# A change to a kernel

A Trainium2 kernel in Tile. Each change is traced through the code before it is run; then its result is given, and at the end why.

## The inputs

From the reference program:

~~~python
D_MODEL = 1024
BATCH = 1
SEQ = 256
DEPTH = 2
GRID_W = 64
CTX_LEN = 256
Q_BLOCK = 128
ROPE_THETA = 10000.0
EPS = 1e-6
N_MOD = 6
MLA_HEADS = 8
MLA_NOPE = 64
MLA_ROPE = 32
MLA_V = 64
MLA_Q_RANK = 384
MLA_KV_RANK = 256
POOL_WINDOWS = (2, 4, 8, 16)
POOL_WIDTH = 512
POOL_GROUP = POOL_WIDTH // len(POOL_WINDOWS)
MIX0_IN = MLA_Q_RANK + MLA_KV_RANK + MLA_ROPE + POOL_WIDTH
MIX0_OUT = MLA_HEADS * MLA_V + POOL_WIDTH
GQA_HEADS = 8
GQA_KV_HEADS = 2
GQA_HEAD_DIM = 128
GQA_GROUP = GQA_HEADS // GQA_KV_HEADS
GQA_Q_W = GQA_HEADS * GQA_HEAD_DIM
GQA_KV_W = GQA_KV_HEADS * GQA_HEAD_DIM
D_FF = 2816
CONV_W = 3
N_EVEN = (DEPTH + 1) // 2
N_ODD = DEPTH // 2
DEPTH_2 = 1
DA_HEADS = 8
DA_HEAD_DIM = 64
DA_V_DIM = 2 * DA_HEAD_DIM
DA_QK_W = DA_HEADS * 2 * DA_HEAD_DIM
DA_V_W = DA_HEADS * DA_V_DIM
DIL_PAIRS = ((128, 1), (512, 4), (2048, 16))
DIL_HEADS_PER_GROUP = 4
DIL_HEADS = DIL_HEADS_PER_GROUP * len(DIL_PAIRS)
DIL_HEAD_DIM = 64
DIL_W = DIL_HEADS * DIL_HEAD_DIM
def setup_inputs(seed=0):
    out = dict(first_inputs(seed))
    for name, value in second_inputs(seed + 1).items():
        if name != "x":
            out[name + "_2"] = value
    return out
def setup_inputs(seed=0):
    import zlib
    import numpy as np
    out = dict(_drawn_inputs(seed))
    spreads = {}
    factors = {'mla_g_q': 8.0,
     'mla_g_kv': 2.669,
     'gqa_g_q': 8.0,
     'gqa_g_k': 8.0,
     'ffn_conv_b': 3.477,
     'lambda_q1_2': 29.016,
     'lambda_k1_2': 56.424,
     'lambda_q2_2': 200.0,
     'lambda_k2_2': 3.51,
     'g_post_ffn2_2': 3.256}
    for name, (base, spread) in spreads.items():
        noise = np.random.default_rng([zlib.crc32(name.encode()), seed]).standard_normal(out[name].shape)
        drawn = base * np.exp(spread * noise) if base else spread * noise
        out[name] = __import__('jax').numpy.asarray(drawn.astype(out[name].dtype))
    for name, factor in factors.items():
        out[name] = (out[name] * factor).astype(out[name].dtype)
    return out
~~~

## The kernel

This version passes the check below. Parts that the changes do not touch are left out, as marked.

~~~python
import math
from contextlib import ExitStack
import numpy as np
import concourse.bass as bass
import concourse.tile as tile
from concourse import mybir
F32 = mybir.dt.float32
F32R = mybir.dt.float32r
I32 = mybir.dt.int32
AF = mybir.ActivationFunctionType
ALU = mybir.AluOpType
AX = mybir.AxisListType
PSUM = bass.MemoryType.PSUM
P = 128
D = 1024
T = 256
KD = D // P
FF = 2816
KF = FF // P
HF = KF // 2
EPS = 1e-6
NEG = -1e30
LAMBDA_INIT = 0.8 - 0.6 * math.exp(-0.3 * 0)
EXP_MAX = 87.0
VECS = [
    ("conv_w", 2 * 3 * KF),
    ("conv_b", 2 * KF),
    ("g_q", 3),
    ("g_kv", 2),
    ("pool_s", 4),
# ... lines 31 to 40 left out
VOFF = {}
# ... lines 42 to 45 left out
NVEC = _o
CONSTS = [("cos_a", 64), ("sin_a", 64), ("cos_c", 256), ("sin_c", 256), ("inv", 8), ("edge", 32),
          ("gq", 128), ("gk", 128)]
COFF = {}
# ... lines 50 to 53 left out
NCONST = _o
MOD_GROUPS = []
# ... lines 56 to 59 left out
TWO_PI_PARTS_BIG = (6.25, 0.033203125, -1.7821788787841797e-05)
TWO_PI_PARTS_BIG += (2 * math.pi - sum(TWO_PI_PARTS_BIG),)
class Root:
    def __init__(self, name, shape, dtype, cls):
        self.name, self.shape, self.dtype, self.cls = name, tuple(shape), dtype, cls
        n = int(np.prod(shape[1:]))
        self.ix = np.arange(n, dtype=np.int32).reshape(shape[1:])
        self.writes, self.reads, self.lastpe = [], [], None
        self.first, self.last, self.left = None, None, 0
        self.tile, self.slot = None, None
# ... lines 70 to 82 left out
class View:
    def __init__(self, root, chain=(), parts=(0, P), ix=None):
        self.root, self.chain, self.parts = root, chain, parts
        self.ix = root.ix if ix is None else ix
    def _next(self, step, parts=None, ix=None):
        return View(self.root, self.chain + (step,), parts or self.parts, self.ix if ix is None else ix)
    def __getitem__(self, key):
        key = key if isinstance(key, tuple) else (key,)
        a, b, _ = key[0].indices(self.parts[1] - self.parts[0])
        p0 = self.parts[0]
        return self._next(("get", key), (p0 + a, p0 + b), self.ix[key[1:]])
# ... lines 94 to 106 left out
    def to_broadcast(self, shape):
        return self._next(("broadcast", shape), ix=np.broadcast_to(self.ix, shape[1:]))
    def bitcast(self, dtype):
        return self._next(("bitcast", dtype))
    def ap(self):
        a = self.root.tile
        for step in self.chain:
            if step[0] == "get":
                a = a[step[1]]
            elif step[0] == "rearrange":
                a = a.rearrange(step[1], **step[2])
            elif step[0] == "broadcast":
                a = a.to_broadcast(step[1])
            else:
                a = a.bitcast(step[1])
        return a
# ... lines 123 to 126 left out
    def __init__(self, program, name):
        self.program, self.name = program, name
    def __getattr__(self, method):
        return lambda *a, **k: self.program.record(self.name, method, a, k)
class Program:
    ENGINES = ("tensor", "scalar", "vector", "gpsimd", "sync")
    LATENCY = {"tensor": 200.0, "scalar": 150.0, "vector": 150.0, "gpsimd": 80.0, "sync": 100.0}
    TO_TENSOR = 110.0
    TICK, WARM = 3410.0, 3060
    DMA_LATENCY = 2000.0
    DMA_RATE = 330.0
    def __init__(self):
        self.ops, self.shift = [], 0
        for e in self.ENGINES:
            setattr(self, e, Engine(self, e))
    def tile(self, shape, dtype, cls, name):
        return View(Root(name, shape, dtype, cls))
    @staticmethod
    def region(v):
        return (v.parts[0], v.parts[1], int(v.ix.min()), int(v.ix.max()))
    @staticmethod
    def overlap(a, b):
        return a[0] < b[1] and b[0] < a[1] and a[2] <= b[3] and b[2] <= a[3]
# ... lines 150 to 228 left out
    def nbytes(self, op):
        v = op.kw["out"] if isinstance(op.kw["out"], View) else op.kw["in_"]
        return (v.parts[1] - v.parts[0]) * v.ix.size * 4
    def schedule(self, capacity):
        import heapq
        ops = self.ops
        N = len(ops)
# ... lines 236 to 241 left out
        live = {c: np.zeros(N + 1, np.int32) for c in capacity}
# ... lines 243 to 255 left out
        front = 0
# ... lines 257 to 260 left out
        while len(order) < N:
# ... lines 262 to 313 left out
            done[i] = True
            moved = False
            while done[front]:
                front += 1
                moved = True
            for u in op.users:
                u.n -= 1
                lat = self.LATENCY[e] + (self.TO_TENSOR if u.engine == "tensor" else 0.0)
                u.ready = max(u.ready, op.end + (lat if u.engine != e or e == "sync" else 0.0))
                if u.n == 0:
                    heapq.heappush(pending[u.engine], (u.ready, u.prio, u.index))
            for r in op.roots:
                r.left -= 1
                if r.left == 0 and r.cls in capacity:
                    free[r.cls].append((op.end + self.LATENCY[e], r.slot))
                    moved = True
            if moved:
                for c, b in blocked.items():
                    for _ in range(min(6, len(b))):
                        p, j = heapq.heappop(b)
                        heapq.heappush(pending[ops[j].engine], (t, p, j))
        order.sort(key=lambda o: (o.start, o.index))
        self.order = order
        return max(o.end for o in order)
    def trace(self, nc, make):
        res = lambda a: a.ap() if isinstance(a, View) else a
        for op in self.order:
            for r in op.roots:
                if r.tile is None:
                    r.tile = make(r)
            getattr(getattr(nc, op.engine), op.method)(*[res(a) for a in op.args],
                                                       **{k: res(v) for k, v in op.kw.items()})
class Net:
    SLOTS = {"act": 32, "raw": 4, "tmp": 7, "row": 6, "small": 24, "psum": 8}
    def __init__(self, ctx, tc, ap, probe=None):
        self.ctx, self.tc, self.ap, self.probe = ctx, tc, ap, probe
        self.nc = Program()
        self.n = 0
    def trace(self):
        tc = self.tc
        model = self.nc.schedule(self.SLOTS)
        pools = {c: self.ctx.enter_context(tc.tile_pool(name=c, bufs=1, **({"space": PSUM} if c == "psum" else {})))
                 for c in ["const", *self.SLOTS]}
        size = {"act": 1024, "raw": 2048, "tmp": 512, "small": 16, "row": 256, "psum": 512}
        def make(r):
            if r.cls == "const":
                return pools["const"].tile(list(r.shape), r.dtype, name=r.name)
            assert int(np.prod(r.shape[1:])) == size[r.cls], r.name
            return pools[r.cls].tile(list(r.shape), r.dtype, tag=f"{r.cls}{r.slot}", name=r.name)
# ... lines 363 to 365 left out
    def nm(self, s):
        self.n += 1
        return f"{s}_{self.n}"
    def const(self, shape, name, dtype=F32):
        return self.nc.tile(shape, dtype, "const", name)
    def act(self, s="act"):
        return self.nc.tile([P, 2, 512], F32R, "act", self.nm(s))
    def actf(self, s="actf"):
        return self.nc.tile([P, 1024], F32, "act", self.nm(s))
    def tmp(self, n=512, s="tmp"):
        return self.nc.tile([P, 512], F32, "tmp", self.nm(s))[:, :n]
    def small(self, n=4):
        return self.nc.tile([P, 16], F32, "small", self.nm("small"))[:, :n]
    def row(self, s="row"):
        return self.nc.tile([P, T], F32, "row", self.nm(s))
    def ps(self, s="ps"):
        return self.nc.tile([P, 512], F32, "psum", self.nm(s))
    def raw(self, name, i, n):
        t = self.nc.tile([P, 2048], F32, "raw", self.nm("raw"))
        self.nc.sync.dma_start(out=t[:, :n], in_=self.ap[name][i, :, :n])
        return t
    def weights(self, name, i, n, unit=256):
        nc = self.nc
        r = self.raw(name, i, n)
        step = 1024 // unit * unit
        parts = []
        for c0 in range(0, n, step):
            m = min(n, c0 + step) - c0
            hi = nc.tile([P, 1024], F32R, "act", self.nm("whi"))
            lo = nc.tile([P, 1024], F32R, "act", self.nm("wlo"))
            nc.scalar.activation(hi[:, :m], r[:, c0:c0 + m], AF.Copy)
            nc.vector.tensor_tensor(lo[:, :m], r[:, c0:c0 + m], hi.bitcast(F32)[:, :m], op=ALU.subtract)
            parts.append((hi, lo))
        return step, parts
    def mm3(self, out, l, r, start, stop):
        mm = self.nc.tensor.matmul
        mm(out, lhsT=l[0], rhs=r[0], start=start, stop=False)
        mm(out, lhsT=l[0], rhs=r[1], start=False, stop=False)
        mm(out, lhsT=l[1], rhs=r[0], start=False, stop=stop)
    def split(self, dst, src, scale=None, bias=None):
        nc = self.nc
        hi, lo = dst
        if scale is None and bias is None:
            nc.scalar.activation(hi, src, AF.Copy)
            nc.vector.tensor_tensor(lo, src, hi.bitcast(F32), op=ALU.subtract)
        elif bias is None:
            nc.scalar.activation(hi, src, AF.Identity, scale=scale)
            nc.vector.scalar_tensor_tensor(lo, src, scale, hi.bitcast(F32), op0=ALU.mult, op1=ALU.subtract)
        else:
            nc.scalar.activation(hi, src, AF.Identity, bias=bias)
            nc.vector.scalar_tensor_tensor(lo, src, bias, hi.bitcast(F32), op0=ALU.add, op1=ALU.subtract)
    def rsqrt(self, src, mul, add, n):
        v = self.small(n)
        self.nc.vector.tensor_scalar(v, src, mul, add, op0=ALU.mult, op1=ALU.add)
        return self.pow_half(v, n)
    def pow_half(self, v, n):
        r = self.small(n)
        self.nc.gpsimd.tensor_tensor(r, v, self.mhalf.to_broadcast([P, n]), op=ALU.pow)
        return r
    def vec(self, name, i):
        o = VOFF[name] + i
        return self.vecs[:, o:o + 1]
    def con(self, name, n=None):
        o = COFF[name]
        return self.consts[:, o:o + (n or dict(CONSTS)[name])]
    def colsum(self, acc, n=2):
        ps = self.ps("sum")
        for j in range(n):
            self.nc.tensor.matmul(ps[:, j:j + 1], lhsT=acc[:, j * P:(j + 1) * P], rhs=self.ones[:, 0:1],
                                  start=True, stop=True)
        return ps[:, 0:n]
    def rows(self, r, n=2):
        ps = self.ps("rows")
        for j in range(n):
            self.nc.tensor.matmul(ps[:, j * P:(j + 1) * P], lhsT=r[:, j:j + 1].to_broadcast([P, P]),
                                  rhs=self.ident, start=True, stop=True)
        return ps[:, :n * P]
    def sq_add(self, acc, src, first, scale=None):
        nc = self.nc
        if first:
            kw = {} if scale is None else {"scale": scale}
            nc.scalar.activation(acc, src, AF.Square, **kw)
        else:
            t = self.tmp(T, "sq")
            kw = {} if scale is None else {"scale": scale}
            nc.scalar.activation(t, src, AF.Square, **kw)
            nc.vector.tensor_tensor(acc, acc, t, op=ALU.add)
    def show(self, name, src):
        if self.probe and name in self.probe:
            self.nc.sync.dma_start(out=self.probe[name], in_=src)
    def setup(self):
# ... lines 457 to 478 left out
        nc.sync.dma_start(out=self.lamv, in_=ap["lamv"])
    def mod_group(self, layer, g):
        nc = self.nc
        ps = self.ps("mod")
        for half in range(2):
            r = self.raw("wmod", (layer * 12 + g) * 2 + half, 2048)
            for kk in range(4):
                k = half * 4 + kk
                for q in range(4):
                    nc.tensor.matmul(ps[32 * q:32 * q + 32, :P], lhsT=self.sc[:, k, :],
                                     rhs=r[:, kk * 512 + q * P:kk * 512 + (q + 1) * P],
                                     start=(k == 0), stop=(k == KD - 1))
        sb = self.tmp(P, "modsb")
        nc.scalar.activation(sb, ps[:, :P], AF.Copy)
        pt = self.ps("modt")
        nc.tensor.transpose(pt[:, :P], sb, self.ident)
        src = pt[:, :P].rearrange("p (q r) -> p q r", q=4)
        o = VOFF["bmod"] + layer * 48
        for q, c in enumerate(MOD_GROUPS[g]):
            nc.vector.tensor_scalar(self.mods[:, layer, c, :], src[:, q, 0:2], self.vecs[:, o + c:o + c + 1],
                                    1.0 if c // KD in (1, 4) else 0.0, op0=ALU.add, op1=ALU.add)
    def mod(self, layer, piece, k, s):
        return self.mods[:, layer, piece * KD + k, s:s + 1]
    def xs(self, k, s):
        return self.X[s][:, k, :]
    def norm_rows(self, acc):
        rb = self.row("rb")
        self.nc.scalar.activation(rb, self.rows(self.rsqrt(self.colsum(acc), 1.0 / D, EPS, 2)), AF.Copy)
        return rb
    def modulated(self, layer, piece, s, k, h, rb):
        t = self.tmp(T, "h")
        self.nc.vector.scalar_tensor_tensor(t, self.xs(k, s), self.mod(layer, piece + 1, k, s), rb,
                                            op0=ALU.mult, op1=ALU.mult)
        d = h[k][:, :, s * T:(s + 1) * T]
        self.split((d[:, 0], d[:, 1]), t, bias=self.mod(layer, piece, k, s))
    def modnorm(self, layer, piece, s, h, acc):
        rb = self.norm_rows(acc)
        for k in range(KD):
            self.modulated(layer, piece, s, k, h, rb)
    def hl(self, t, a, b):
        return t[:, 0, a:b], t[:, 1, a:b]
    def whl(self, w, a, b):
        step, parts = w
        hi, lo = parts[a // step]
        o = a // step * step
        return hi[:, a - o:b - o], lo[:, a - o:b - o]
    def softmax_t(self, scores, n, scale_eng=None):
        nc = self.nc
        m = self.small(1)
        nc.vector.tensor_reduce(m, scores, axis=AX.X, op=ALU.max, negate=True)
        e = self.tmp(n, "e")
        l = self.small(1)
        nc.scalar.activation(e, scores, AF.Exp, bias=m, accum_out=l)
        r = self.small(1)
        nc.vector.reciprocal(r, l)
        nc.vector.tensor_scalar(e, e, r, None, op0=ALU.mult)
        return e
# ... lines 536 to 538 left out
        for c0 in range(0, nk, 2):
# ... lines 540 to 549 left out
    def rope_pairs(self, dst, x, cos, sin, shape):
        nc = self.nc
        h, n = shape
        t = self.tmp(h * n, "rope").rearrange("p (h n) -> p h n", h=h)
        nc.vector.tensor_tensor(t[:, :, 0::2], x[:, :, 1::2], sin[:, :, 0::2], op=ALU.mult)
        nc.vector.tensor_tensor(t[:, :, 1::2], x[:, :, 0::2], sin[:, :, 1::2], op=ALU.mult)
        nc.vector.tensor_tensor(dst, x, cos, op=ALU.mult)
        nc.vector.tensor_tensor(dst, dst, t, op=ALU.add)
    def layer0_mixer(self, acc):
# ... lines 559 to 617 left out
        PAD = 8
        NP = T + 2 * PAD
# ... lines 620 to 668 left out
        vt = {}
# ... lines 670 to 704 left out
        for hd in range(8):
# ... lines 706 to 718 left out
            for s in range(2):
                k0, nk = (0, 4) if s == 0 else (T, 2)
                es = []
                for j in range(2):
                    pscore = self.ps("s")
                    q0 = s * T + j * P
                    self.mm3(pscore[:, :nk * P], (qT[:96, 0, q0:q0 + P], qT[:96, 1, q0:q0 + P]),
                             (kT[:96, 0, k0:512], kT[:96, 1, k0:512]), True, True)
                    es.append(self.softmax_t(pscore[:, :nk * P], nk * P))
                pT = self.transposed(es, nk)
                for c in range(nk):
                    kc = c + (2 if s else 0)
                    va = vt[kc // 2, kc % 2]
                    self.mm3(po[:64, s * T:(s + 1) * T], (va[:, 0, hd * 64:(hd + 1) * 64], va[:, 1, hd * 64:(hd + 1) * 64]),
                             self.hl(pT[c // 2], (c % 2) * T, (c % 2 + 1) * T), c == 0, c == nk - 1)
            if hd % 2 == 0:
                att.append(self.act("att"))
            p0 = (hd % 2) * 64
            self.split((att[-1][p0:p0 + 64, 0], att[-1][p0:p0 + 64, 1]), po[:64])
            self.mod_group(0, 4 + hd)
        for i in range(4):
            self.show(f"att_{i}", att[i].bitcast(F32)[:, 0, :])
        src = att + pool_out
        acc2 = [self.acc(s) for s in range(2)]
        for b in range(4):
            w = self.weights("wout0", b, 2048)
            for mm in range(2):
                m = b * 2 + mm
                ps = self.ps("out")
                for k in range(KD):
                    self.mm3(ps, self.whl(w, k * 256 + mm * P, k * 256 + (mm + 1) * P), self.hl(src[k], 0, 512),
                             k == 0, k == KD - 1)
                for s in range(2):
                    self.residual(0, 2, m, s, ps[:, s * T:(s + 1) * T], acc2[s])
        return acc2
    def acc(self, s):
        return self.row("acc")
    def edge_lo(self, g):
        return (1 << g) - 1
    def residual(self, layer, piece, m, s, ps, acc):
        nc = self.nc
        nc.vector.scalar_tensor_tensor(self.xs(m, s), ps, self.mod(layer, piece, m, s), self.xs(m, s),
                                       op0=ALU.mult, op1=ALU.add)
        if acc is not None:
            self.sq_add(acc, self.xs(m, s), m == 0)
    def conv_act(self, layer, i, pg, pu, n, dst):
        nc = self.nc
        cw = lambda tap: self.vec("conv_w", (layer * 3 + tap) * KF + i)
        c = self.tmp(n, "conv")
        nc.scalar.activation(c, pg, AF.Identity, scale=cw(1), bias=self.vec("conv_b", layer * KF + i))
        c3, g3 = (t.rearrange("p (s n) -> p s n", n=T) for t in (c, pg))
        nc.vector.scalar_tensor_tensor(c3[:, :, 1:T], g3[:, :, 0:T - 1], cw(0), c3[:, :, 1:T],
                                       op0=ALU.mult, op1=ALU.add)
        nc.vector.scalar_tensor_tensor(c3[:, :, 0:T - 1], g3[:, :, 1:T], cw(2), c3[:, :, 0:T - 1],
                                       op0=ALU.mult, op1=ALU.add)
        nc.scalar.activation(c, c, AF.Silu)
        nc.vector.tensor_tensor(c, c, pu, op=ALU.mult)
        self.split(dst, c)
    def layer0_ffn(self, acc):
        h = [self.act("h") for _ in range(KD)]
        for s in range(2):
            self.modnorm(0, 3, s, h, acc[s])
        acc2 = [self.acc(s) for s in range(2)]
        for half in range(2):
            mid = []
            for i in range(half * HF, (half + 1) * HF):
                w = self.weights("wup0", i, 2048)
                pg, pu = self.ps("g"), self.ps("u")
                for k in range(KD):
                    r = self.hl(h[k], 0, 512)
                    self.mm3(pg, self.whl(w, k * 256, k * 256 + P), r, k == 0, k == KD - 1)
                for k in range(KD):
                    r = self.hl(h[k], 0, 512)
                    self.mm3(pu, self.whl(w, k * 256 + P, (k + 1) * 256), r, k == 0, k == KD - 1)
                a = self.act("mid")
                self.conv_act(0, i, pg, pu, 512, (a[:, 0], a[:, 1]))
                mid.append(a)
            for m in range(KD):
                w = self.weights("wdn0", half * KD + m, HF * P, P)
                ps = self.ps("dn")
                for k in range(HF):
                    self.mm3(ps, self.whl(w, k * P, (k + 1) * P), self.hl(mid[k], 0, 512), k == 0, k == HF - 1)
                for s in range(2):
                    self.residual(0, 5, m, s, ps[:, s * T:(s + 1) * T], acc2[s] if half else None)
        return acc2
    def headnorm(self, ps, gain, j, rope, mul, add):
        nc = self.nc
        ss = self.small(2)
        for hd in range(2):
            junk = self.tmp(P, "junk")
            nc.scalar.activation(junk, ps[:, hd * P:(hd + 1) * P], AF.Square, accum_out=ss[:, hd:hd + 1])
        r = self.rsqrt(ss, mul, add, 2)
        q = self.tmp(T, "q")
        for hd in range(2):
            nc.vector.scalar_tensor_tensor(q[:, hd * P:(hd + 1) * P], ps[:, hd * P:(hd + 1) * P], r[:, hd:hd + 1],
                                           self.con(gain), op0=ALU.mult, op1=ALU.mult)
        if not rope:
            return q
        o = self.tmp(T, "qr")
        v = lambda t: t.rearrange("p (h n) -> p h n", h=2)
        tab = lambda n: (self.con(n)[:, j * P:(j + 1) * P].rearrange("p (h n) -> p h n", h=1)
                         .to_broadcast([P, 2, P]))
        self.rope_pairs(v(o), v(q), tab("cos_c"), tab("sin_c"), (2, P))
        return o
    def tok_mm(self, h, j, s, w, n, kk=None):
        ps = self.ps("tm")
        for k in range(KD):
            self.mm3(ps[:, :n], self.hl(h[k], s * T + j * P, s * T + (j + 1) * P),
                     self.whl(w, k * n, (k + 1) * n), k == 0, k == KD - 1)
        return ps[:, :n]
    def layer1(self, acc):
        nc = self.nc
        h = [self.act("h") for _ in range(KD)]
        for s in (1, 0):
            self.modnorm(1, 0, s, h, acc[s])
        kT = [self.act("kT") for _ in range(2)]
        w = self.weights("win1", 0, 2048)
        for s in (1, 0):
            ks = []
            for j in range(2):
                ps = self.tok_mm(h, j, s, w, 256)
                ks.append(self.headnorm(ps, "gk", j, s == 0, 1.0 / P, EPS))
            pt = self.ps("kT")
            for hd in range(2):
                for j in range(2):
                    nc.tensor.transpose(pt[:, hd * T + j * P:hd * T + (j + 1) * P], ks[j][:, hd * P:(hd + 1) * P],
                                        self.ident)
            for hd in range(2):
                d = kT[hd][:, :, s * T:(s + 1) * T]
                self.split((d[:, 0], d[:, 1]), pt[:, hd * T:(hd + 1) * T])
        w = self.weights("win1", 1, 2048)
        vt = {}
        for s in (1, 0):
            a = self.act("v")
            for j in range(2):
                ps = self.tok_mm(h, j, s, w, 256)
                self.split(self.hl(a, j * T, (j + 1) * T), ps)
            vt[s] = a
        att = []
        for b in range(4):
            w = self.weights("win1", 2 + b, 2048)
            qs = []
            for j in range(2):
                ps = self.tok_mm(h, j, 0, w, 256)
                qs.append(self.headnorm(ps, "gq", j, True, 1.0, P * EPS))
            pt = self.ps("qT")
            for hd in range(2):
                for j in range(2):
                    nc.tensor.transpose(pt[:, hd * T + j * P:hd * T + (j + 1) * P], qs[j][:, hd * P:(hd + 1) * P],
                                        self.ident)
            qT = self.act("qT")
            self.split((qT[:, 0], qT[:, 1]), pt)
            a = self.act("att")
            for hd in range(2):
                kv = (b * 2 + hd) // 4
                es = []
                for j in range(2):
                    pscore = self.ps("s")
                    self.mm3(pscore, self.hl(qT, hd * T + j * P, hd * T + (j + 1) * P), self.hl(kT[kv], 0, 512),
                             True, True)
                    es.append(self.softmax_t(pscore, 512))
                pT = self.transposed(es, 4)
                po = self.ps("o")
                for c in range(4):
                    va = vt[c // 2]
                    o = (c % 2) * T + kv * P
                    self.mm3(po[:, :T], self.hl(va, o, o + P), self.hl(pT[c // 2], (c % 2) * T, (c % 2 + 1) * T),
                             c == 0, c == 3)
                self.split(self.hl(a, hd * T, (hd + 1) * T), po[:, :T])
                self.mod_group(1, 4 + b * 2 + hd)
            att.append(a)
        acc2 = self.acc(0)
        for b in range(4):
            w = self.weights("wout1", b, 2048)
            for mm in range(2):
                m = b * 2 + mm
                ps = self.ps("out")
                for k in range(KD):
                    self.mm3(ps[:, :T], self.whl(w, k * 256 + mm * P, k * 256 + (mm + 1) * P), self.pair(att, k),
                             k == 0, k == KD - 1)
                self.residual(1, 2, m, 0, ps[:, :T], acc2)
        return acc2
    def pair(self, tiles, k):
        return self.hl(tiles[k // 2], (k % 2) * T, (k % 2 + 1) * T)
    def ffn256(self, up, dn, rhs, act_fn, out_fn):
        mid = [self.act("mid") for _ in range(HF)]
        for i in range(KF):
            w = self.weights(up, i, 2048)
            pg, pu = self.ps("g")[:, :T], self.ps("u")[:, :T]
            for k in range(KD):
                self.mm3(pg, self.whl(w, k * 256, k * 256 + P), rhs(k), k == 0, k == KD - 1)
            for k in range(KD):
                self.mm3(pu, self.whl(w, k * 256 + P, (k + 1) * 256), rhs(k), k == 0, k == KD - 1)
            act_fn(i, pg, pu, self.pair(mid, i))
        for m in range(KD):
            ps = self.ps("dn")[:, :T]
            for half in range(2):
                w = self.weights(dn, m * 2 + half, HF * P, P)
                for kk in range(HF):
                    k = half * HF + kk
                    self.mm3(ps, self.whl(w, kk * P, (kk + 1) * P), self.pair(mid, k), k == 0, k == KF - 1)
            out_fn(m, ps)
    def layer1_ffn(self, acc):
        nc = self.nc
        h = [self.act("h") for _ in range(KD // 2)]
        rb = self.norm_rows(acc)
        for k in range(KD):
            t = self.tmp(T, "h")
            nc.vector.scalar_tensor_tensor(t, self.xs(k, 0), self.mod(1, 4, k, 0), rb, op0=ALU.mult, op1=ALU.mult)
            self.split(self.pair(h, k), t, bias=self.mod(1, 3, k, 0))
        a1, a2 = self.acc(0), self.acc(1)
        a = [self.act("a") for _ in range(KD // 2)]
        gfp = self.const([P, KD], "gfp")
        o1, o2 = VOFF["g_final"], VOFF["pre1"]
        nc.vector.tensor_tensor(gfp, self.vecs[:, o1:o1 + KD], self.vecs[:, o2:o2 + KD], op=ALU.mult)
        def out(m, ps):
            self.residual(1, 5, m, 0, ps, a1)
            self.split(self.pair(a, m), self.xs(m, 0), scale=gfp[:, m:m + 1])
            self.sq_add(a2, self.xs(m, 0), m == 0, scale=self.vec("g_final", m))
        self.ffn256("wup1", "wdn1", lambda k: self.pair(h, k),
                    lambda i, pg, pu, d: self.conv_act(1, i, pg, pu, T, d), out)
        s1, s2 = self.colsum(a1), self.colsum(a2)
        r1 = self.rsqrt(s1, 1.0 / D, EPS, 2)
        v = self.small(2)
        nc.vector.tensor_tensor(v, s2, r1, op=ALU.mult)
        nc.vector.tensor_tensor(v, v, r1, op=ALU.mult)
        r2 = self.rsqrt(v, 1.0 / D, EPS, 2)
        r12 = self.small(2)
        nc.vector.tensor_tensor(r12, r1, r2, op=ALU.mult)
        rr = self.row("rr")
        nc.scalar.activation(rr, self.rows(r12), AF.Copy)
        rb = self.rows(r1)
        for k in range(KD):
            nc.vector.scalar_tensor_tensor(self.xs(k, 0), self.xs(k, 0), self.vec("g_final", k), rb,
                                           op0=ALU.mult, op1=ALU.mult)
            self.show(f"x1_{k}", self.xs(k, 0))
        return a, rr
    def swiglu(self, up, dn, a, rr):
        nc = self.nc
        def act_fn(i, pg, pu, d):
            g = self.tmp(T, "g")
            nc.vector.tensor_tensor(g, pg, rr, op=ALU.mult)
            u = self.tmp(T, "u")
            nc.vector.tensor_tensor(u, pu, rr, op=ALU.mult)
            nc.scalar.activation(g, g, AF.Silu)
            nc.gpsimd.tensor_tensor(g, g, u, op=ALU.mult)
            self.split(d, g)
        acc = self.acc(0)
        def out(m, ps):
            nc.scalar.activation(self.xs(m, 1), ps, AF.Copy)
            self.sq_add(acc, ps, m == 0)
        self.ffn256(up, dn, lambda k: self.pair(a, k), act_fn, out)
        return acc
    def post(self, acc, post, half, pre, emit=None):
        nc = self.nc
        gp = self.const([P, KD], self.nm("gp"))
# ... lines 975 to 978 left out
        acc2 = self.acc(1)
# ... lines 980 to 1026 left out
        ps = self.ps("lam")
# ... lines 1028 to 1045 left out
    def rope2(self, x, j, heads):
        nc = self.nc
        v = x.rearrange("p (h e) -> p h e", e=64)[:, :, 0:16]
        t = self.tmp(heads * 16, "rope").rearrange("p (h n) -> p h n", h=heads)
        tab = lambda a: a[:, j:j + 1, :]
        sn = tab(self.sin2)
        nc.vector.tensor_tensor(t[:, :, 0:8], v[:, :, 8:16], sn[:, :, 0:8].to_broadcast([P, heads, 8]), op=ALU.mult)
        nc.vector.tensor_tensor(t[:, :, 8:16], v[:, :, 0:8], sn[:, :, 8:16].to_broadcast([P, heads, 8]), op=ALU.mult)
        nc.vector.tensor_tensor(v, v, tab(self.cos2).to_broadcast([P, heads, 16]), op=ALU.mult)
        nc.vector.tensor_tensor(v, v, t, op=ALU.add)
    def mixer2(self, a, acc):
# ... lines 1057 to 1066 left out
        def prod(j, w, n):
            ps = self.ps("tm")
            kk = len(w) and KD // len(w)
            for k in range(KD):
                x = self.pair(a, k)
                l = x[0][:, j * P:(j + 1) * P], x[1][:, j * P:(j + 1) * P]
                o = (k % kk) * n
                self.mm3(ps[:, :n], l, self.whl(w[k // kk], o, o + n), k == 0, k == KD - 1)
            return ps[:, :n]
# ... lines 1076 to 1253 left out
        acc2 = self.acc(0)
        for b in range(4):
            w = self.weights("wo2", b, 2048)
            for mm in range(2):
                m = b * 2 + mm
                ps = self.ps("out")[:, :T]
                for k in range(KD):
                    self.mm3(ps, self.whl(w, k * 256 + mm * P, k * 256 + (mm + 1) * P), self.pair(mg, k), k == 0,
                             k == KD - 1)
                nc.scalar.activation(self.xs(m, 1), ps, AF.Copy)
                self.sq_add(acc2, ps, m == 0)
        return acc2
    def gate_tile(self, i):
        if i % 2 == 0:
            self._gt = self.actf("gate")
        return self._gt[:, (i % 2) * 512:(i % 2 + 1) * 512]
    def run(self):
        nc = self.nc
        self.setup()
        acc = [self.acc(s) for s in range(2)]
        for s in range(2):
            for k in range(KD):
                self.sq_add(acc[s], self.xs(k, s), k == 0)
        self.rope_tables2()
        self.gsub = self.const([P, 1], "gsub")
        nc.vector.tensor_scalar(self.gsub, self.vec("subln", 0), 1.0 - LAMBDA_INIT, None, op0=ALU.mult)
        acc = self.layer0_mixer(acc)
        acc = self.layer0_ffn(acc)
        for g in range(4):
            self.mod_group(1, g)
        acc = self.layer1(acc)
        a, rr = self.layer1_ffn(acc)
        acc = self.swiglu("wgu1", "wd1", a, rr)
        a, acc = self.post(acc, "post1", 0.5, "pre_mix")
        self.lambdas()
        acc = self.mixer2(a, acc)
        a, acc = self.post(acc, "post_mix", 1.0, "pre2")
        rr = self.row("rr2")
        nc.scalar.activation(rr, self.rows(self.rsqrt(self.colsum(acc), 1.0 / D, EPS, 2)), AF.Copy)
        acc = self.swiglu("wgu2", "wd2", a, rr)
        def emit(k):
            nc.sync.dma_start(out=self.ap["out"][:, k, :], in_=self.xs(k, 0))
        self.post(acc, "post2", 0.5, None, emit)
        return self.trace()
def _fm(v):
    v = np.asarray(v).reshape(-1, P)
    return v.T
def _kblocks(w, cols):
    K, N = w.shape[0] // P, w.shape[1]
    return np.ascontiguousarray(w.reshape(K, P, N // cols, cols).transpose(2, 1, 0, 3).reshape(N // cols, P, K * cols))
def _pair_blocks(w):
    K = w.shape[0] // P
    a = w.reshape(K, P, 2, KF, P).transpose(3, 1, 0, 2, 4)
    return np.ascontiguousarray(a.reshape(KF, P, K * 2 * P))
def _down(w, half_major):
    a = w.reshape(2, HF, P, KD, P)
    a = a.transpose(0, 3, 2, 1, 4) if half_major else a.transpose(3, 0, 2, 1, 4)
    return np.ascontiguousarray(a.reshape(2 * KD, P, HF * P))
def _constants():
    f = np.float32
    c = {}
    rows = T // 64
    row = np.repeat(np.arange(rows, dtype=f), 64)
    col = np.tile(np.arange(64, dtype=f), rows)
    def tables(dim):
        nf = dim // 4
        freq = (f(10000.0) ** (-np.arange(nf, dtype=f) / f(nf))).astype(f)
        ang = np.concatenate([row[:, None] * freq, col[:, None] * freq], -1).astype(f).astype(np.float64)
        co, si = np.cos(ang).astype(f), np.sin(ang).astype(f)
        co2 = np.repeat(co, 2, axis=1)
        si2 = np.stack([-si, si], -1).reshape(T, dim)
        lay = lambda t: t.reshape(2, P, dim).transpose(1, 0, 2).reshape(P, 2 * dim)
        return lay(co2), lay(si2)
    c["cos_a"], c["sin_a"] = tables(32)
    c["cos_c"], c["sin_c"] = tables(128)
    c["inv"] = np.tile((500000.0 ** (-np.arange(0, 16, 2) / 16.0)).astype(f), (P, 1))
    e = np.zeros(32, f)
    for g in range(4):
        w, half, o = 2 << g, 1 << g, (1 << g) - 1
        for t in range(half):
            e[o + t] = w / (t + half)
        for i in range(half - 1):
            t = T - half + 1 + i
            e[16 + o + i] = w / (T - t + half)
    c["edge"] = np.tile(e, (P, 1))
    i, j = np.arange(T)[:, None], np.arange(T)[None, :]
    ok = [np.abs(i - j) <= 64, (i - j) % 4 == 0, (i - j) % 16 == 0]
    m = np.stack([np.where(o, f(0), f(NEG)) for o in ok])
    return c, m.reshape(3, 2, P, T).transpose(2, 0, 1, 3).reshape(P, -1)
def _pack(i):
# ... lines 1344 to 1362 left out
    o["consts"] = np.concatenate([c[n] for n, _ in CONSTS], axis=1)
    o["pos"] = a["positions_2"].reshape(2, P).T
    o["lamv"] = np.stack([a[n][0] for n in ("lambda_q1_2", "lambda_k1_2", "lambda_q2_2", "lambda_k2_2")], axis=1)
    chunks = a["w_mod"].reshape(2, 2, 4, P, 48, P)
    o["wmod"] = np.stack([chunks[:, :, :, :, list(g)] for g in MOD_GROUPS], axis=1).transpose(0, 1, 2, 4, 3, 5, 6) \
        .reshape(48, P, 2048)
    w = a["mix0_w_in"][0]
    w9 = np.concatenate([w[:, :672], np.zeros((P, 672), f)]).reshape(3, 3, P, 672)
    o["win0a"] = w9.transpose(0, 2, 1, 3).reshape(3, P, 2016)
    o["win0p"] = _kblocks(w[:, 672:], 256)
    o["wuq"] = _kblocks(a["mla_w_uq"][0], 384)
    o["wkv"] = _kblocks(np.concatenate([a["mla_w_uk"][0], a["mla_w_uv"][0]], axis=1), 1024)
    o["wpool"] = a["pool_w"][0].transpose(1, 0, 2).reshape(1, P, 512)
    o["wout0"] = _kblocks(a["mix0_w_out"][0], 256)
    w = a["gqa_w_in"][0]
    o["win1"] = _kblocks(np.concatenate([w[:, 1024:], w[:, :1024]], axis=1), 256)
    o["wout1"] = _kblocks(a["gqa_w_out"][0], 256)
    for l in range(2):
        o[f"wup{l}"] = _pair_blocks(a["ffn_w_up"][l])
        o[f"wdn{l}"] = _down(a["ffn_w_down"][l], l == 0)
        o[f"wgu{l + 1}"] = _pair_blocks(a[f"w_gu{l + 1}_2"][0])
        o[f"wd{l + 1}"] = _down(a[f"w_down{l + 1}_2"][0], False)
    w = a["w_in_2"][0]
    qkv = w[:, :3072].reshape(D, 3, 4, 256).transpose(0, 2, 1, 3).reshape(D, 3072)
    o["win2a"] = _kblocks(qkv, 256)
    dil = w[:, 3072:5376].reshape(2, 4, P, 3, 3, 2, P)
    o["win2d"] = dil.transpose(5, 3, 0, 2, 1, 4, 6).reshape(12, P, 4 * 384)
    o["win2g"] = _kblocks(w[:, 5376:], 256)
    o["wpa"] = _kblocks(a["w_proj_a_2"][0], 256)
    o["wpb"] = _kblocks(a["w_proj_b_2"][0], 1024)
    o["wo2"] = _kblocks(a["w_out_2"][0], 256)
    return {k: np.ascontiguousarray(v) for k, v in o.items()}
def kernel(**inputs):
    import concourse.bacc as _bacc
    from concourse.bass_utils import run_bass_kernel_spmd as _run
    nc = _bacc.Bacc("TRN2", target_bir_lowering=False, num_devices=1)
    arrays = _pack(inputs)
    ap = {n: nc.dram_tensor(n, v.shape, mybir.dt.from_np(v.dtype), kind="ExternalInput").ap()
          for n, v in arrays.items()}
    ap["out"] = nc.dram_tensor("out", (P, KD, T), F32, kind="ExternalOutput").ap()
# ... lines 1403 to 1405 left out
    got = np.asarray(r.results[0]["out"])
    return np.ascontiguousarray(got.transpose(2, 1, 0).reshape(1, T, D))
~~~

## The check

Each version is built for the chip and then run in the instruction-level simulator with its race detector on. The run must end, and the outputs must be finite and agree with the reference within bounds. A version can fail by a data race, a semaphore race, a deadlock, NaN or inf, wrong values, a read of memory that it has not written, or a refusal by the build. The simulator fills memory that was never written with NaN and refuses most reads of bytes that still belong to an earlier tile. Tile gives a tile its slot at its first write; tiles of one tag take their slots in the order in which the code first writes them, while other ready work may be reordered; a deadlock over slots is found when the kernel is built.

## Change 1, to the kernel above

~~~diff
--- before.py
+++ after.py
@@ -326,6 +326,7 @@
                 r.left -= 1
                 if r.left == 0 and r.cls in capacity:
                     free[r.cls].append((op.end + self.LATENCY[e], r.slot))
+                    live[r.cls][front:r.last + 1] -= 1
                     moved = True
             if moved:
                 for c, b in blocked.items():
@@ -740,16 +741,23 @@
             self.show(f"att_{i}", att[i].bitcast(F32)[:, 0, :])
         src = att + pool_out
         acc2 = [self.acc(s) for s in range(2)]
-        for b in range(4):
-            w = self.weights("wout0", b, 2048)
-            for mm in range(2):
-                m = b * 2 + mm
-                ps = self.ps("out")
-                for k in range(KD):
-                    self.mm3(ps, self.whl(w, k * 256 + mm * P, k * 256 + (mm + 1) * P), self.hl(src[k], 0, 512),
-                             k == 0, k == KD - 1)
-                for s in range(2):
-                    self.residual(0, 2, m, s, ps[:, s * T:(s + 1) * T], acc2[s])
+        w = {}
+        def out(m, s0, s1):
+            if m // 2 not in w:
+                w[m // 2] = self.weights("wout0", m // 2, 2048)
+            o = m % 2 * P
+            ps = self.ps("out")
+            c0, c1 = s0 * T, s1 * T
+            for k in range(KD):
+                self.mm3(ps[:, c0:c1], self.whl(w[m // 2], k * 256 + o, k * 256 + o + P), self.hl(src[k], c0, c1),
+                         k == 0, k == KD - 1)
+            for s in range(s0, s1):
+                self.residual(0, 2, m, s, ps[:, s * T:(s + 1) * T], acc2[s])
+        for m in range(4):
+            out(m, 0, 2)
+        for s in range(2):
+            for m in range(4, KD):
+                out(m, s, s + 1)
         return acc2
     def acc(self, s):
         return self.row("acc")
@@ -783,23 +791,37 @@
             mid = []
             for i in range(half * HF, (half + 1) * HF):
                 w = self.weights("wup0", i, 2048)
-                pg, pu = self.ps("g"), self.ps("u")
-                for k in range(KD):
-                    r = self.hl(h[k], 0, 512)
-                    self.mm3(pg, self.whl(w, k * 256, k * 256 + P), r, k == 0, k == KD - 1)
-                for k in range(KD):
-                    r = self.hl(h[k], 0, 512)
-                    self.mm3(pu, self.whl(w, k * 256 + P, (k + 1) * 256), r, k == 0, k == KD - 1)
                 a = self.act("mid")
-                self.conv_act(0, i, pg, pu, 512, (a[:, 0], a[:, 1]))
+                for s0, s1 in ((0, 1), (1, 2)) if i == 0 else ((0, 2),):
+                    c0, c1 = s0 * T, s1 * T
+                    pg, pu = self.ps("g"), self.ps("u")
+                    for ps, o in ((pg, 0), (pu, P)):
+                        for k in range(KD):
+                            self.mm3(ps[:, c0:c1], self.whl(w, k * 256 + o, k * 256 + o + P), self.hl(h[k], c0, c1),
+                                     k == 0, k == KD - 1)
+                    self.conv_act(0, i, pg[:, c0:c1], pu[:, c0:c1], c1 - c0, (a[:, 0, c0:c1], a[:, 1, c0:c1]))
                 mid.append(a)
-            for m in range(KD):
-                w = self.weights("wdn0", half * KD + m, HF * P, P)
+                if half and i % 2 == 0:
+                    self.mod_group(1, (i - HF) // 2)
+                if not half and i % 2:
+                    self.mod_group(1, 6 + i // 2)
+            w = {}
+            def down(m, s0, s1):
+                if m not in w:
+                    w[m] = self.weights("wdn0", half * KD + m, HF * P, P)
                 ps = self.ps("dn")
+                c0, c1 = s0 * T, s1 * T
                 for k in range(HF):
-                    self.mm3(ps, self.whl(w, k * P, (k + 1) * P), self.hl(mid[k], 0, 512), k == 0, k == HF - 1)
-                for s in range(2):
+                    self.mm3(ps[:, c0:c1], self.whl(w[m], k * P, (k + 1) * P), self.hl(mid[k], c0, c1),
+                             k == 0, k == HF - 1)
+                for s in range(s0, s1):
                     self.residual(0, 5, m, s, ps[:, s * T:(s + 1) * T], acc2[s] if half else None)
+            both = KD - 3 if half else KD
+            for m in range(both):
+                down(m, 0, 2)
+            for s in range(2):
+                for m in range(both, KD):
+                    down(m, s, s + 1)
         return acc2
     def headnorm(self, ps, gain, j, rope, mul, add):
         nc = self.nc
@@ -829,15 +851,22 @@
     def layer1(self, acc):
         nc = self.nc
         h = [self.act("h") for _ in range(KD)]
-        for s in (1, 0):
+        for s in range(2):
             self.modnorm(1, 0, s, h, acc[s])
         kT = [self.act("kT") for _ in range(2)]
-        w = self.weights("win1", 0, 2048)
-        for s in (1, 0):
+        wk = self.weights("win1", 0, 2048)
+        wv = self.weights("win1", 1, 2048)
+        vt = {}
+        for s in range(2):
             ks = []
             for j in range(2):
-                ps = self.tok_mm(h, j, s, w, 256)
+                ps = self.tok_mm(h, j, s, wk, 256)
                 ks.append(self.headnorm(ps, "gk", j, s == 0, 1.0 / P, EPS))
+            a = self.act("v")
+            for j in range(2):
+                ps = self.tok_mm(h, j, s, wv, 256)
+                self.split(self.hl(a, j * T, (j + 1) * T), ps)
+            vt[s] = a
             pt = self.ps("kT")
             for hd in range(2):
                 for j in range(2):
@@ -846,14 +875,6 @@
             for hd in range(2):
                 d = kT[hd][:, :, s * T:(s + 1) * T]
                 self.split((d[:, 0], d[:, 1]), pt[:, hd * T:(hd + 1) * T])
-        w = self.weights("win1", 1, 2048)
-        vt = {}
-        for s in (1, 0):
-            a = self.act("v")
-            for j in range(2):
-                ps = self.tok_mm(h, j, s, w, 256)
-                self.split(self.hl(a, j * T, (j + 1) * T), ps)
-            vt[s] = a
         att = []
         for b in range(4):
             w = self.weights("win1", 2 + b, 2048)
@@ -885,7 +906,6 @@
                     self.mm3(po[:, :T], self.hl(va, o, o + P), self.hl(pT[c // 2], (c % 2) * T, (c % 2 + 1) * T),
                              c == 0, c == 3)
                 self.split(self.hl(a, hd * T, (hd + 1) * T), po[:, :T])
-                self.mod_group(1, 4 + b * 2 + hd)
             att.append(a)
         acc2 = self.acc(0)
         for b in range(4):
@@ -1279,8 +1299,6 @@
         nc.vector.tensor_scalar(self.gsub, self.vec("subln", 0), 1.0 - LAMBDA_INIT, None, op0=ALU.mult)
         acc = self.layer0_mixer(acc)
         acc = self.layer0_ffn(acc)
-        for g in range(4):
-            self.mod_group(1, g)
         acc = self.layer1(acc)
         a, rr = self.layer1_ffn(acc)
         acc = self.swiglu("wgu1", "wd1", a, rr)
~~~

### Trace

1. The diff, in order.
 - Hunk 1, `schedule`: adds `live[r.cls][front:r.last + 1] -= 1` when a root is released.
 - Hunk 2, `layer0_mixer` output: `out(m, s0, s1)` with a dict `w` of `wout0` blocks; m 0..3 at 512 columns, m 4..7 at 256 columns per s. Tags `act`, `raw`, `psum`; accumulators `acc2[s]`.
 - Hunk 3, `layer0_ffn`: i == 0 is split over s; `mod_group(1, ...)` calls enter the loop; `down(m, s0, s1)` splits the last three m of half 1.
 - Hunk 4, start of `layer1`: s order becomes 0, 1; `wk` and `wv` are loaded together; V is made before the K transposes.
 - Hunk 5: the later V loop goes.
 - Hunk 6: `self.mod_group(1, 4 + b * 2 + hd)` goes.
 - Hunk 7, `run`: the loop `for g in range(4): self.mod_group(1, g)` goes.

2. Hunk 1. Can the subtraction hit wrong places? It runs when `r.left == 0`, so every op of the root is done. `front` is the first op not done, and the slice is empty if it has passed `r.last`. Where `live` is raised and compared lies in the omitted part of `schedule`, so its effect on slot choice cannot be settled here. The slot release itself, `free[r.cls].append(...)`, is unchanged.

3. Hunk 2, shapes and indices. For m = 0: `w[0]`, o = 0, columns 0:512, eight k. For m = 5: `w[2]`, o = 128, and k = 7 gives 7*256+128 = 1920 to 2048. `step` is 1024, so `whl` uses part 1, offsets 896:1024, in range. With s = 1 the output is `ps[:, 256:512]` and the right side `hl(src[k], 256, 512)`, both 256 wide.
 Could the first `start` of one half clear the other half's sum? Each call takes a fresh `self.ps("out")`, a [P, 512] fp32 tile of 2 KiB, one whole bank. The Trainium skill's PSUM page says that the first matmul clears the bits of its bank and quadrants; here that bank holds one group only. Closed.

4. Hunk 2, accumulators and slots. `sq_add(acc, ..., m == 0)` makes the first write of both `acc2` rows in `out(0, 0, 2)`, before any add. Blocks 2 and 3 stay alive across both s: each is two parts of hi and lo, so 4 + 4 = 8 `act` slots, beside 8 of `src`; 16 of 32.

5. Hunk 3, the split of i == 0. Is the narrow `conv_act` legal? `n` is 256, `c` is a 256-column view, and the rearrange with `n=T` gives one sequence; `g3[:, :, 0:T - 1]` stays within it. The old code also convolved each 256-column sequence apart, so no neighbour column is lost. `a[:, 0, c0:c1]` is written for s = 0 and then s = 1, which fills 512 columns of both planes before `mid[0]` is read. Closed.

6. Hunk 3, `down`. For half 0, `both` is 8 and all m run at 512. For half 1 it is 5: m 0..4 at 512, then m 5..7 with s = 0, then s = 1. The three retained blocks have n = 11*128 = 1408, two parts each, 4 slots each: 12, plus 11 of `mid`, is 23 of 32. In half 0: 8 of h, 11 of mid and 4 of weights make 23. The `acc2` first write is again m = 0 in half 1.

7. Hunks 4 and 5. Does V or K lose a writer? Both s write `vt[s]` (columns 0:256 and 256:512) and `kT[hd][:, :, s*T:(s+1)*T]`, before the b loop reads them. Slots: 8 of h, 2 of kT, 8 of weights and 2 of v, 20. `wk` and `wv` are the same blocks 0 and 1 as before. The order over s alters no value.

8. Hunks 3, 6 and 7 together: who now makes the layer 1 modulation? Before, `for g in range(4)` gave groups 0..3 and `4 + b * 2 + hd`, with b 0..3 and hd 0..1, gave 4..11: all 12. The new calls are
 `if half and i % 2 == 0: self.mod_group(1, (i - HF) // 2)` and
 `if not half and i % 2: self.mod_group(1, 6 + i // 2)`.
 KF = 2816/128 = 22 and HF = 11. In half 0, i runs 0..10; the odd ones are 1, 3, 5, 7, 9, giving 6, 7, 8, 9, 10. In half 1, i runs 11..21; the even ones are 12, 14, 16, 18, 20, giving 1//2 = 0, 3//2 = 1, 5//2 = 2, 7//2 = 3, 9//2 = 4. At the last trip, i = 21 is odd and calls nothing. The set is 0..4 and 6..10. Groups 5 and 11 have no call.

9. Are the chunks of groups 5 and 11 read, and could another group write them? `mod_group` writes `self.mods[:, layer, c, :]` for the four c of `MOD_GROUPS[g]`. The packing `chunks[..., list(g)] for g in MOD_GROUPS` reshaped to 48 rows (2 layers, 12 groups, 2 halves) fixes 12 groups of four, 48 places. Layer 1 reads `mod(1, piece, k, s)` as pieces 0 and 1 in `modulated`, 2 in `residual` after `wout1`, 4 and 3 in `layer1_ffn`, and 5 in its `out`, each for k 0..7: all 48 columns. The earlier 12 calls had to cover 48 columns with 48 places, so each column has exactly one group. Eight columns of `mods` for layer 1 therefore lose their only visible writer.

10. Could an unseen line fill them? Lines of `setup` are omitted, and no printed line clears `mods`; the printed lines show only `mod_group` writing it. A clear there would turn the failure into wrong values. Without one, the [P, 1] scalar operand of `scalar_tensor_tensor`, or the bias of `activation`, is read from bytes never written.

11. Would a schedule avoid it? No; the missing writes are absent from the recorded program, so every order reaches the read. The other hunks showed nothing that comes earlier on the printed lines, apart from the unseen use of `live`. The forecast is a read, in layer 1 at the first use of a column from group 5 or 11, of `mods` bytes that nothing wrote; the NaN held there would follow into the output.

Verdict before the run: it reads memory that it has not written, or goes out of bounds (chance of passing: 4 in 100).

### Result

The version read memory that it had not written, or went out of bounds.

~~~text
RuntimeError: Attempt to read data for sbuf tensor mods_283 (id: 73) accessed memory that's uninitialized
~~~

## Trying a fix

Steps 8 and 9 found it: the message's `mods_283` (id 73) is the `mods` tile, whose columns from layer 1 groups 5 and 11 have no writer. Both parity tests pick five of eleven trips; a repair must supply six per half, which swapping them does.

~~~diff
--- before.py
+++ after.py
@@ -802,7 +802,7 @@
                     self.conv_act(0, i, pg[:, c0:c1], pu[:, c0:c1], c1 - c0, (a[:, 0, c0:c1], a[:, 1, c0:c1]))
                 mid.append(a)
-                if half and i % 2 == 0:
+                if half and i % 2:
                     self.mod_group(1, (i - HF) // 2)
-                if not half and i % 2:
+                if not half and i % 2 == 0:
                     self.mod_group(1, 6 + i // 2)
             w = {}
~~~

Half 0 now takes i = 0, 2, ..., 10 and gives groups 6 to 11; half 1 takes i = 11, 13, ..., 21 and gives 0 to 5. All twelve precede `layer1`, each once. Each added call needs the same `raw`, `tmp` and `psum` tiles as its neighbours, and releases them. What remains is the unseen use of `live` in `schedule`, or a later fault in layer 1 that the first one hid; the build already succeeded, so the use of `live` weighs little. Chance of passing: 90 in 100.

The patched version passed the check.

The run confirms that the patched version builds and passes the check, with all twelve layer 1 groups called; it was not run on a chip. The patch cures the fault and gives up no part of the change. "a repair must supply six per half" is false: it need only call groups 5 and 11 before their columns are read, for instance in `run` before `self.layer1(acc)`. No hunk was tested alone.

## Why change 1 failed

The rule is that every column of `mods` that is read needs a writer. It comes from the code: `mod_group` writes only the four chunks of its own group, and layer 1 reads all six pieces for k 0 to 7. Before the change, two loops whose indices join at 3 and 4 covered the groups.

On a chip the layer would use SBUF contents never computed, so the modulation would be wrong (not run).

The trace in hindsight. Step 8 decided it; its recount holds. Step 9 holds too: 12 groups of four make 48 columns, all read by layer 1.

One claim in step 11 is false: "the NaN held there would follow into the output". The run ended with a RuntimeError at the read of `mods`.

Step 10 left open whether omitted lines of `setup` clear `mods`; the message settles that they do not cover the bytes read. Step 2 rested on omitted lines of `schedule`; the patched version keeps that subtraction and passed, which shows no fault in it here but does not prove it for other programs. No second fault appeared.

To carry over. When calls that fill parts of a table move from one loop to another with new index arithmetic, list every index the new calls produce, first and last trip included, and compare the set with the old one and with the reads.
